# A change to a kernel

A Trainium2 kernel in raw Bass. Each change is traced through the code before it is run; then its result is given, and at the end why.

## The inputs

From the reference program:

~~~python
D_MODEL = 1024
BATCH = 1
SEQ = 512
DEPTH = 2
DEC_BATCH = 1
DEC_SEQ = 32
PAST_LEN = 256
CHUNK = 64
Q_BLOCK = 128
N_MEM = 256
MEM_HEADS = 4
MEM_HEAD = D_MODEL // MEM_HEADS
MEM_SCALE = MEM_HEAD ** -0.5
RG_WIDTH = D_MODEL // 4
RG_BLOCKS = 4
RG_BLOCK = RG_WIDTH // RG_BLOCKS
CONV_W = 4
LRU_C = 8.0
RW_HEADS = 4
RW_HEAD = 64
RW_WIDTH = RW_HEADS * RW_HEAD
RW_DECAY_LORA = 32
RW_A_LORA = 32
RW_G_LORA = 64
RW_IN = 3 * RW_WIDTH + RW_DECAY_LORA + RW_A_LORA + RW_G_LORA
RW_SPLITS = [RW_WIDTH, 2 * RW_WIDTH, 3 * RW_WIDTH, 3 * RW_WIDTH + RW_DECAY_LORA,
             3 * RW_WIDTH + RW_DECAY_LORA + RW_A_LORA]
GN_EPS = 64e-5
L2_EPS = 1e-12
MLA_HEADS = 8
QK_NOPE = 64
QK_ROPE = 32
V_HEAD = 64
Q_LORA = 256
KV_LORA = 128
MLA_IN = Q_LORA + KV_LORA + QK_ROPE
MLA_WIDTH = MLA_HEADS * V_HEAD
MLA_SCALE = (QK_NOPE + QK_ROPE) ** -0.5
ROPE_BASE = 10000.0
MIX_IN = 2 * RG_WIDTH + RW_IN + MLA_IN
MIX_SPLITS = [RG_WIDTH, 2 * RG_WIDTH, 2 * RG_WIDTH + RW_IN]
EPS = 1e-6
~~~

The reference program's inputs, by name, type and shape:

~~~text
x_prompt: float32 [1, 512, 1024]
x_sample: float32 [1, 32, 1024]
state_rg_conv: float32 [2, 1, 3, 256]
state_rg_h: float32 [2, 1, 256]
state_rw_shift: float32 [2, 1, 896]
state_rw_wkv: float32 [2, 1, 4, 64, 64]
cache_mla_ckv: float32 [2, 1, 256, 128]
cache_mla_krope: float32 [2, 1, 256, 32]
cache_mem_k: float32 [2, 1, 256, 4, 256]
cache_mem_v: float32 [2, 1, 256, 4, 256]
mem_prompt: float32 [1, 256, 1024]
norm_mix: float32 [2, 1024]
w_in: float32 [2, 1024, 1824]
rg_conv_w: float32 [2, 4, 256]
rg_conv_b: float32 [2, 256]
rg_wa: float32 [2, 4, 64, 64]
rg_ba: float32 [2, 256]
rg_wx: float32 [2, 4, 64, 64]
rg_bx: float32 [2, 256]
rg_lambda: float32 [2, 256]
rw_mu: float32 [2, 896]
rw_w0: float32 [2, 256]
rw_w2: float32 [2, 32, 256]
rw_a0: float32 [2, 256]
rw_a2: float32 [2, 32, 256]
rw_g2: float32 [2, 64, 256]
rw_k_k: float32 [2, 256]
rw_k_a: float32 [2, 256]
rw_r_k: float32 [2, 4, 64]
rw_gn_w: float32 [2, 256]
rw_gn_b: float32 [2, 256]
mla_q_norm: float32 [2, 256]
mla_kv_norm: float32 [2, 128]
mla_w_uq: float32 [2, 256, 8, 96]
mla_w_uk: float32 [2, 128, 8, 64]
mla_w_uv: float32 [2, 128, 8, 64]
w_out: float32 [2, 1024, 1024]
norm_mem: float32 [2, 1024]
norm_mem_kv: float32 [2, 1024]
mem_w_q: float32 [2, 1024, 4, 256]
mem_w_k: float32 [2, 1024, 4, 256]
mem_w_v: float32 [2, 1024, 4, 256]
mem_w_o: float32 [2, 4, 256, 1024]
norm_ffn: float32 [2, 1024]
ffn_w1: float32 [2, 1024, 4096]
ffn_w2: float32 [2, 4096, 1024]
norm_final: float32 [1024]
~~~

## The kernel

This version passes the check below. Parts that the changes do not touch are left out, as marked.

~~~python
import numpy as np
import concourse.bass as bass
from concourse import mybir
from contextlib import ExitStack
DEPTH, SEQ, DEC, PAST, D = 2, 512, 32, 256, 1024
T = SEQ + DEC
HALF = T // 2
KT = D // 128
MEM, MHEADS = 256, 4
RG_COLS, CONV = 2, 4
RGW = (CONV - 1) + SEQ + (CONV - 1) + DEC
XCW = RGW - (CONV - 1)
XH = XCW // 2 + 1
RWT = 7
RWW = 1 + SEQ + 1 + DEC
CH = 64
GRP = 128
NG = SEQ // GRP + 1
FR = NG * GRP
HEADS, NOPE, ROPE = 8, 64, 32
QKD = NOPE + ROPE
KEYS = T + PAST
MLA_SCALE = float(QKD) ** -0.5
MEM_SCALE = 256.0 ** -0.5
FF = 32
EPS, GN_EPS, L2_EPS = 1e-6, 64e-5, 1e-12
EXP_HALF = float(np.exp(-0.5))
GELU_C = float(np.sqrt(2.0 / np.pi))
NEG = -1e30
VEC = {}
# ... lines 31 to 37 left out
NV = _n
LW = {}
# ... lines 40 to 44 left out
NLW = _n
CST = {}
_n = 0
for _name, _w in (("ident", 128), ("ones", 128), ("bones", 128), ("mask2", 256), ("lev", 6 * 128),
                  ("lev1t", 128), ("cos", T), ("sin", T), ("reset", GRP), ("maskq", 128), ("maskk", 128), ("g_final", 8)):
    CST[_name] = _n
    _n += _w
NCST = _n
N_IN = 15
STREAM = [(st, i) for st, n in (("in", N_IN), ("out", 8), ("mk", 8), ("mv", 8), ("mq", 8), ("mo", 8)) for i in range(n)]
for _g in (0, 1, 2, 3, 4):
    if _g < 4:
        STREAM += [("f1", 8 * _g + i) for i in range(8)]
    if _g > 0:
        STREAM += [("f2", 8 * (_g - 1) + i) for i in range(8)]
NT = len(STREAM)
TILE = {t: i for i, t in enumerate(STREAM)}
RING = 3
SPLIT = 3
EVAC_ENGINE = {st: "act" if st in ("mk", "mv") else "dve" for st, _ in STREAM}
EVACUATED = [t for t in STREAM if t[0] != "mv" or t[1] % 2]
EVAC_PER_LAYER = {e: sum(EVAC_ENGINE[t[0]] == e for t in EVACUATED) for e in ("act", "dve")}
RUNS = [(0, N_IN), (N_IN, NT + N_IN), (NT + N_IN, 2 * NT)]
def evac_value(layer, tile):
    eng = EVAC_ENGINE[STREAM[tile][0]]
    return eng, layer * EVAC_PER_LAYER[eng] + sum(
        EVAC_ENGINE[t[0]] == eng and t in EVACUATED for t in STREAM[:tile + 1])
OUTS = [("y_out", (128, 8, T)), ("last_out", (DEPTH, 128, 30)), ("wkv_out", (DEPTH, 128, 2, 2, 128)),
        ("ckv_out", (DEPTH, 128, T)), ("kr_out", (DEPTH, ROPE, T)),
        ("memk_out", (DEPTH, 128, 8, MEM)), ("memv_out", (DEPTH, 128, 2, D))]
UNITS = [(h, b) for h in range(HEADS) for b in range(5)]
PIECES = [(0, 256), (256, 512), (512, T)]
USES = [("v", j) for j in range(5)] + [("p", 3), ("p", 4), ("v", 5), ("v", 6), ("p", 0), ("p", 1), ("p", 2)]
for _u, (_h, _b) in enumerate(UNITS):
    USES.append(("s", _u))
    if _h + 1 < HEADS:
        USES.append(("p", 5 * (_h + 1) + _b))
MUNITS = [(h, b) for h in range(MHEADS) for b in range(5)]
MEM_STEPS = [("", 0)] * 18
for _u, (_h, _b) in enumerate(MUNITS):
    MEM_STEPS += [("score", _u), ("turn", _u - 1) if _u else ("", 0),
                  ("weigh", 4 * (_h - 1) + _b) if _h and _b < 4 else ("", 0)] + [("", 0)] * (_b == 4)
MEM_STEPS += [("turn", len(MUNITS) - 1)] + [("weigh", 4 * MHEADS - 4 + _i) for _i in range(4)]
NSTATE = 2 * NG - 1
PER_LAYER = {
    "sq_ready": 24, "sq_added": 21, "rms_sum": 3, "rms_rstd": 3, "h_hi": 40, "h_ready": 40,
    "frames_zeroed": 1, "rows_kept": 2,
    "rg_conv": 1, "rg_z": 4, "rg_gates": 1, "rg_gelu_in": 1, "rg_gelu": 1, "rg_ix": 1, "rg_ln": 1, "rg_q": 1,
    "rg_sq": 1, "rg_done": 1,
# ... lines 94 to 108 left out
def build(nc, wall, lw_d, vec_d, cst_d, x_d, mem_d, mks_d, mvs_d, outs):
    F32, F32R = mybir.dt.float32, mybir.dt.float32r
    ALU = mybir.AluOpType
    ACT = mybir.ActivationFunctionType
    AX = mybir.AxisListType.X
    ctx = ExitStack()
    with ctx:
        base = nc.sbuf_base + -nc.sbuf_base % 32
        def place(name, col, shape, dtype):
            return nc.alloc_sbuf_tensor_at(name, shape, dtype, offset=base + 4 * col)
        def sem(name):
            return ctx.enter_context(nc.semaphore(name))
        ARENA = 53200
        col = {}
        def carve(at, limit, **shapes):
            got = []
            for name, shape in shapes.items():
                col[name] = at
                got.append(place(name, at, (128,) + shape, F32)[(slice(None),) * (len(shape) + 1)])
                at += int(np.prod(shape))
                at += -at % 8
            assert at <= limit, (at, limit)
            col["end"] = at
            return got
        xT, hT, ring, lw, vec, derv, cst, rs, stat, last_rows, mrs = carve(
            0, ARENA, xT=(8, T), hT=(8, T), ring=(RING, 8, 128), lw=(NLW,), vec=(DEPTH, NV), derv=(DEPTH, 12),
            cst=(NCST,), rs=(T,), stat=(64,), last_rows=(30,), mrs=(MEM,))
        FIX = col["end"]
# ... lines 137 to 140 left out
        MIX = FIX + 8 * T + 2 * SPLIT * 1024
# ... lines 142 to 150 left out
        en1, en, ep, ee, bf, be, LG, MG, X, XT, P, TT, Rt, yl, rf, AR, BE, KE, S, Vm, Wm, Ym = carve(
            FIX, MIX, en1=(2, 128), en=(2, 128), ep=(2, 128), ee=(2, 128), bf=(2, 128), be=(2, 128),
            LG=(4, 256), MG=(4, 256), X=(4, 128), XT=(4, 128), P=(4, 128), TT=(4, 128), Rt=(4, 128), yl=(2, 128),
# ... lines 154 to 158 left out
        yrw = hT[:, 2:4, :]
        e1, e2 = hT[:, 4:6, :], hT[:, 6:8, :]
        mem32, = carve(MIX, ARENA, mem32=(8, MEM))
        msq, = carve(col["kk"], col["cq"], msq=(2, MEM))
        memL = place("memL", MIX, [128, 8, MEM], F32R)
        memH = place("memH", MIX + 8 * MEM, [128, 8, MEM], F32R)
        oT, mq, mks, mvs, mkp, mvp, mP, mPT, sq = carve(
            MIX, ARENA, oT=(8, T), mq=(8, T), mks=(8, MEM), mvs=(2, D), mkp=(8, MEM), mvp=(2, D), mP=(3, 256),
            mPT=(2, 2, T), sq=(2, T))
        hid, = carve(MIX, col["sq"], hid=(2, 8, T))
        hidL = place("hidL", MIX, [128, 2, 8, T], F32R)
        hidH = place("hidH", MIX + 16 * T, [128, 2, 8, T], F32R)
        PS = ctx.enter_context(nc.psum_tensor("PS", [128, 8 * 512], F32))
        def C(name, a, b, rows=slice(0, 128)):
            return cst[rows, CST[name] + a:CST[name] + b]
        def V(l, name, i=0):
            return vec[:, l, VEC[name] + i:VEC[name] + i + 1]
        def W(name, a, b, rows=slice(0, 128)):
            return lw[rows, LW[name] + a:LW[name] + b]
        def bc(ap, n):
            return ap.unsqueeze(1).to_broadcast([128, n, ap.shape[-1]])
        def plain(ap):
            return ap.bitcast(F32)
        def pair(ap, n=2):
            return ap.rearrange("p (a b) -> p a b", a=n)
        ident, ones, bones = (C(n, 0, 128) for n in ("ident", "ones", "bones"))
# ... lines 185 to 187 left out
        def K(i):
            return stat[:, i:i + 1]
        def Q(q, n=T):
            return PS[:, q * 1024 + 512 - (n + 1) // 2:q * 1024 + 512 - (n + 1) // 2 + n]
        def bank(i, a=0, b=512):
            return PS[:, i * 512 + a:i * 512 + b]
        w_load = [sem(f"w_load{i}") for i in range(RING)]
        pe_done = sem("pe_done")
        w_hi, w_lo = sem("w_hi"), sem("w_lo")
        evac = {"act": sem("evac_act"), "dve": sem("evac_dve")}
        vec_ld, cst_ld, x_ld = sem("vec_ld"), sem("cst_ld"), [sem(f"x_ld{i}") for i in range(4)]
        lw_ld, mem_ld, tokens_ld = sem("lw_ld"), sem("mem_ld"), sem("tokens_ld")
# ... lines 200 to 205 left out
        before = dict(sq_ready=8, sq_added=7, rms_sum=1, rms_rstd=1)
        def at(l, name, i=1):
            return before.get(name, 0) + l * PER_LAYER[name] + i
        def tile_no(l, st, i=0):
            return l * NT + TILE[(st, i)]
        def wait_tile(e, l, st, i):
            e.wait_ge(pe_done, tile_no(l, st, i) + 1)
        def wait_evac(e, l, st, i):
            eng, v = evac_value(l, TILE[(st, i)])
            e.wait_ge(evac[eng], v)
        def bank_of(use):
            return 4 + USES.index(use) % 2
        def values(j):
            return av[:, (j + 2) % 7, :]
        def wait_bank(e, l, use):
# ... lines 221 to 231 left out
            else:
                e.wait_ge(s["k_out"], at(l, "k_out", 2 * (n // 5) + n % 5 - 2))
        def in_turn(*programs):
            left = list(programs)
            while left:
                left = [p for p in left if next(p, "end") != "end"]
        def values_bank(l, i):
            return 6 if i // 2 % 2 else 2 * (tile_no(l, "mv") % 2)
        def split_now(n):
            return any(a + 2 <= n < b for a, b in RUNS)
        block = ctx.enter_context(nc.Block())
        @block.sync
        def _(e):
            def load(n):
                if n >= RING:
                    e.wait_ge(w_lo, n - RING + 1)
                e.dma_start(ring[:, n % RING, :, :].rearrange("p a b -> p (a b)"),
                            wall[n // NT, n % NT]).then_inc(w_load[n % RING], 16)
            e.dma_start(vec[:, :, :], vec_d).then_inc(vec_ld, 16)
            load(0)
            for i in range(4):
                e.dma_start(xT[:, 2 * i:2 * i + 2, :], x_d[:, 2 * i:2 * i + 2, :]).then_inc(x_ld[i], 16)
            load(1)
            e.dma_start(cst[:, :], cst_d).then_inc(cst_ld, 16)
            for n in range(2, DEPTH * NT):
                load(n)
            for k in range(8):
                e.wait_ge(y_ready, k + 1)
                e.dma_start(outs["y_out"][:, k, :], hT[:, k, :]).then_inc(stored["y"], 16)
            e.wait_ge(stored["y"], 16 * 8)
        @block.gpsimd
        def _(e):
            def put(kind, out, src):
                e.dma_start(out, src).then_inc(stored[kind], 16)
            def add_squares(r):
                for k in range(1, 8):
                    e.wait_ge(s["sq_ready"], 8 * r + k + 1)
                    if k > 1:
                        e.wait_ge(s["sq_added"], 7 * r + k - 1)
                    e.tensor_tensor(sq[:, 0, :], sq[:, 0, :], sq[:, 1, :], ALU.add).then_inc(s["sq_added"], 1)
            add_squares(0)
            e.dma_start(lw[:, :], lw_d[0]).then_inc(lw_ld, 16)
            for l in range(DEPTH):
                if l:
                    e.wait_ge(pe_done, l * NT)
                    e.wait_ge(stored["last"], 16 * l)
                e.memset(xs[:, :, T:FR], 0.0)
                e.memset(ell[:, :, T:FR], 0.0)
                e.memset(bneg[:, :, T:FR], 0.0)
                e.memset(kk[:, :, T:FR], 0.0)
                wait_evac(e, l, "in", N_IN - 1)
                for m in (AR, BE, KE):
                    e.memset(m, 0.0)
# ... lines 285 to 291 left out
                e.wait_ge(s["rg_done"], at(l, "rg_done"))
                e.tensor_copy(pair(last_rows[:, 26:30]), rh[:, :, SEQ - 1:T:DEC]).then_inc(s["rows_kept"], 1)
                e.wait_ge(s["rows_kept"], at(l, "rows_kept", 2))
                put("last", outs["last_out"][l], last_rows[:, :])
# ... lines 296 to 317 left out
                        e.wait_ge(msq_ready, k + 1)
                        if k > 1:
                            e.wait_ge(msq_added, k - 1)
                        e.tensor_tensor(msq[:, 0, :], msq[:, 0, :], msq[:, 1, :], ALU.add).then_inc(msq_added, 1)
                wait_tile(e, l, "out", 0)
                e.wait_ge(stored["latent"], 32 * (l + 1))
                if l + 1 < DEPTH:
                    e.dma_start(lw[:, :], lw_d[l + 1]).then_inc(lw_ld, 16)
                e.dma_start(mks[:, :, :], mks_d[l]).then_inc(mem_ld, 16)
                e.dma_start(mvs[:, :, :], mvs_d[l]).then_inc(mem_ld, 16)
                add_squares(3 * l + 1)
                wait_evac(e, l, "mk", 7)
                put("mem", outs["memk_out"][l], mkp)
                wait_evac(e, l, "mv", 7)
                put("mem", outs["memv_out"][l], mvp)
                add_squares(3 * l + 2)
                add_squares(3 * l + 3)
            for kind, n in (("last", 1), ("wkv", 2), ("latent", 2), ("mem", 2)):
                e.wait_ge(stored[kind], 16 * n * DEPTH)
        @block.tensor
        def _(e):
            def mm(out, a, b, start=True, stop=True):
                return e.matmul(out, lhsT=a, rhs=b, start=start, stop=stop)
            def halves(out, a, b, start=True, stop=True, n=T):
                h = (n + 1) // 2
                mm(out[:, 0:h], a, b[:, 0:h], start, stop)
                return mm(out[:, h:n], a, b[:, h:n], start, stop)
            def rms(r):
                e.wait_ge(s["sq_added"], 7 * (r + 1))
                halves(Q(2), ones, sq[:, 0, :]).then_inc(s["rms_sum"], 1)
            def three(product, out, a, b, first, last):
                product(out, a[0], b[0], first, False)
                product(out, a[0], b[1], False, False)
                return product(out, a[1], b[0], False, last)
            def dense(*args, **kw):
                for _ in dense_steps(*args, **kw):
                    pass
            def dense_steps(l, st, group=None, h_from=0):
                for i in range(*((0, {"in": N_IN}.get(st, 8)) if group is None else (8 * group, 8 * group + 8))):
                    t = TILE[(st, i)]
                    n = l * NT + t
                    slot = n % SPLIT
                    e.wait_ge(w_lo, n + 1)
                    if n >= 2:
                        eng, v = evac_value((n - 2) // NT, (n - 2) % NT)
                        e.wait_ge(evac[eng], v)
                    if st == "f2" and i % 8 == 0:
                        e.wait_ge(s["hid_lo"], at(l, "hid_lo", i + 8))
                    out = Q(n % 2)
                    if st == "mv":
                        w = [p[:, slot].rearrange("p (a b) n -> p a (b n)", b=2) for p in (wH, wL)]
                        for m in range(2):
                            for k in range(4 * (i % 2), 4 * (i % 2) + 4):
                                last = three(mm, bank(values_bank(l, i) + m, 0, 256),
                                             [p[:, k, 128 * m:128 * m + 128] for p in (memH, memL)],
                                             [p[:, k % 4, :] for p in w], k == 0, k == 7)
                        last.then_inc(pe_done, 1)
                        continue
                    for k in range(8):
                        w = [p[:, slot, k, :] for p in (wH, wL)]
                        if st == "mk":
                            last = three(mm, bank(2 * (n % 2), 0, MEM), w, [p[:, k, :] for p in (memH, memL)],
                                         k == 0, k == 7)
                        elif st == "f2":
                            last = three(halves, out, w, [p[:, i // 8 % 2, k, :] for p in (hidH, hidL)],
                                         k == 0, k == 7)
                        else:
                            if i == 0:
                                e.wait_ge(s["h_ready"], at(l, "h_ready", h_from + k + 1))
                            last = three(halves, out, w, [p[:, k, :] for p in (hH, hL)], k == 0, k == 7)
                        if k == 7:
                            last.then_inc(pe_done, 1)
                        yield
                    if (st, i) == ("in", 0):
                        rms(3 * l)
                    if (st, i) == ("in", 12):
                        e.wait_ge(s["lat_sq"], at(l, "lat_sq"))
                        for t in range(2):
                            halves(Q(2), ones, lat_sq[:, t, :], t == 0, t == 1)
                        halves(Q(3), ones, lat_sq[:, 2, :]).then_inc(s["lat_sum"], 1)
                    if (st, i) == ("out", 1) and l == 0:
                        e.wait_ge(msq_added, 7)
                        mm(bank(6, 0, MEM), ones, msq[:, 0, :]).then_inc(mem_sum, 1)
                    if (st, i) == ("mk", 3):
                        rms(3 * l + 1)
                    if (st, i) == ("f1", 0):
                        rms(3 * l + 2)
            e.wait_ge(cst_ld, 16)
            for l in range(DEPTH):
                dense(l, "in", h_from=0)
                e.wait_ge(lw_ld, 16 * (l + 1))
                e.wait_ge(s["rg_conv"], at(l, "rg_conv"))
                wait_evac(e, l, "in", N_IN - 1)
                e.wait_ge(s["lat_rstd"], at(l, "lat_rstd"))
                for g, name in enumerate(("wa", "wx")):
# ... lines 413 to 430 left out
                    def turn_tokens(g):
                        e.wait_ge(s["factors"], at(l, "factors", g + 1))
                        for t in range(2):
                            e.transpose(bank(0, 128 * t, 128 * t + 128), xs[:, 4 + t, GRP * g:GRP * g + GRP], ident)
                            e.transpose(bank(0, 256 + 128 * t, 384 + 128 * t), af[:, t, :], ident)
                            e.transpose(bank(1, 128 * t, 128 * t + 128), be[:, t, :], ident)
                            last = e.transpose(bank(1, 256 + 128 * t, 384 + 128 * t), ke[:, t, :], ident)
                        last.then_inc(s["tok_T"], 1)
# ... lines 439 to 483 left out
                        def both(m, t):
                            return m[:, t, :].rearrange("p (a b) -> p a b", a=3)[:, 0:3:2, :]
# ... lines 486 to 628 left out
                    mm(bank(bank_of(("v", n)))[0:src.shape[-1], :], src, W("uv", 0, 512)).then_inc(s["v_mm"], 1)
                e.wait_ge(s["rg_done"], at(l, "rg_done"))
                in_turn(recurrence(), attention())
                dense(l, "out", h_from=8)
                e.wait_ge(s["memn"], at(l, "memn"))
                dense(l, "mk")
                dense(l, "mv")
                def attention_mem():
                    for kind, n in MEM_STEPS:
                        if kind == "score":
                            u, (h, b) = n, MUNITS[n]
                            if u == 0:
                                wait_evac(e, l, "mv", 7)
                                e.wait_ge(mem_ld, 32 * (l + 1))
                            if b == 0:
                                wait_evac(e, l, "mq", 2 * h + 1)
                            if u >= 2:
                                e.wait_ge(s["m_exp"], at(l, "m_exp", u - 1))
                            m = 128 if b < 4 else DEC
                            keys = mkp if b < 4 else mks
                            for j in range(2):
                                last = mm(bank(4 + u % 2, 0, MEM)[0:m, :], mq[:, 2 * h + j, 128 * b:128 * b + m],
                                          keys[:, 2 * h + j, :], j == 0, j == 1)
                            last.then_inc(s["m_score"], 1)
                        elif kind == "turn":
                            u, m = n, 128 if MUNITS[n][1] < 4 else DEC
                            e.wait_ge(s["m_norm"], at(l, "m_norm", u + 1))
                            if u:
                                e.wait_ge(s["m_T_out"], at(l, "m_T_out", u))
                            for j in range(2):
                                last = e.transpose(bank(6, 128 * j, 128 * j + m),
                                                   mP[0:m, u % 2, 128 * j:128 * j + 128], ident[0:m, 0:m])
                            last.then_inc(s["m_T"], 1)
                        elif kind == "weigh":
                            h, i = n // 4, n % 4 // 2
                            va, a, b = ((mvp, 0, SEQ), (mvs, SEQ, T))[n % 2]
                            e.wait_ge(s["m_T_out"], at(l, "m_T_out", 5 * h + 5))
                            if n:
                                e.wait_ge(s["m_o"], at(l, "m_o", n))
                            for j in range(2):
                                last = mm(bank(7, 0, b - a), va[:, j, 256 * h + 128 * i:256 * h + 128 * i + 128],
                                          mPT[:, h % 2, j, a:b], j == 0, j == 1)
                            last.then_inc(s["m_pv"], 1)
                        yield
                in_turn(dense_steps(l, "mq", h_from=16), attention_mem())
                dense(l, "mo", h_from=24)
                for g in range(5):
                    if g < 4:
                        dense(l, "f1", g, h_from=32)
                    if g:
                        dense(l, "f2", g - 1)
            rms(3 * DEPTH)
        @block.scalar
        def _(e):
            steps = 0
            def act(out, in_, f, **kw):
                return e.activation(out, in_, f, **kw)
            def link(ins):
                nonlocal steps
                steps += 1
                ins.then_inc(astep, 1)
                e.wait_ge(astep, steps)
            def split(n):
                e.wait_ge(w_load[n % RING], 16 * (n // RING + 1))
                if n >= SPLIT:
                    e.wait_ge(pe_done, n - SPLIT + 1)
                act(wH[:, n % SPLIT], ring[:, n % RING], ACT.Copy).then_inc(w_hi, 1)
            def ahead(l, st, i):
                n = tile_no(l, st, i) + 2
                if split_now(n):
                    split(n)
            def square(r, k):
                if k == 0 and r:
                    e.wait_ge(s["rms_sum"], r)
                if k > 1:
                    e.wait_ge(s["sq_added"], 7 * r + k - 1)
                act(sq[:, min(k, 1), :], xT[:, k, :], ACT.Square).then_inc(s["sq_ready"], 1)
            def rstd(r):
                e.wait_ge(s["rms_sum"], r + 1)
                link(act(rs, Q(2), ACT.Ln, scale=1.0 / D, bias=K(C_EPS)))
                act(rs, rs, ACT.Exp, scale=-0.5).then_inc(s["rms_rstd"], 1)
            def scaled_hi(l, gain, k):
                act(hH[:, k, :], xT[:, k, :], ACT.Copy, scale=V(l, gain, k)).then_inc(s["h_hi"], 1)
            def mixed_hi(src, k):
                act(hH[:, k, :], src[:, k, :], ACT.Copy).then_inc(s["h_hi"], 1)
# ... lines 714 to 722 left out
            for l in range(DEPTH):
# ... lines 724 to 774 left out
                def decays(g):
                    e.wait_ge(s["decay_cum"], at(l, "decay_cum", g + 1))
                    act(stat[:, 24 + 4 * (g % 2):28 + 4 * (g % 2)], Lc.rearrange("p a (c n) -> p (a c) n", c=2)[:, :, CH - 1], ACT.Exp,
                        scale=-1.0)
                    act(ep, Lc, ACT.Exp)
                    act(ee, le, ACT.Exp)
                    link(act(en1, dm, ACT.Exp, scale=-1.0))
                    act(en, Lc, ACT.Exp, scale=-1.0).then_inc(s["decay_exp"], 1)
                def recurrence():
                    def tokens_out(g):
                        e.wait_ge(s["tok_T"], at(l, "tok_T", g + 1))
                        for t in range(2):
                            act(Vm[:, t, :].rearrange("p (a b) -> p a b", a=3)[:, 0:3:2, :],
                                pair(bank(0, 128 * t, 128 * t + 128)), ACT.Copy)
                            act(Rt[:, 2 * t:2 * t + 2, 0:64], pair(bank(0, 256 + 128 * t, 384 + 128 * t)), ACT.Copy)
                        for c in range(2):
                            act(BE[rows_of[c], :, c, :], pair(bank(1, 0, 256))[rows_of[c]], ACT.Copy)
                            last = act(KE[rows_of[c], :, c, :], pair(bank(1, 256, 512))[rows_of[c]], ACT.Copy)
                        last.then_inc(s["tok_out"], 1)
# ... lines 794 to 833 left out
                def nope_out(n):
                    h, p = n // 5, n % 5
                    if h >= 2:
                        e.wait_ge(s["a_score"], at(l, "a_score", 5 * (h - 1)))
                    e.wait_ge(s["q_mm"], at(l, "q_mm", 3 * h + p + 1))
                    a, b = PIECES[p]
                    act(aq[0:64, h % 2, a:b], bank(bank_of(("p", n)), 0, b - a)[0:64, :],
                        ACT.Copy).then_inc(s["nope_out"], 1)
                def keys_out(n):
                    h = n // 5
                    if h >= 2:
                        e.wait_ge(s["a_score"], at(l, "a_score", 5 * (h - 1)))
                    e.wait_ge(s["k_mm"], at(l, "k_mm", 2 * h + n % 5 - 2))
                    a, b = (0, SEQ) if n % 5 == 3 else (SEQ, KEYS)
                    act(ak[0:64, h % 2, a:b], bank(bank_of(("p", n)), 0, b - a)[0:64, :],
                        ACT.Copy).then_inc(s["k_out"], 1)
                def turned_out(u):
                    h, b = UNITS[u]
                    e.wait_ge(s["a_T"], at(l, "a_T", u + 1))
                    if b < 4:
                        last = act(aPT[:, u % 2, 0:128 * b + 128], bank(6, 0, 128 * b + 128), ACT.Copy)
                    else:
                        act(aPT[0:DEC, u % 2, 0:DEC], bank(6, 0, DEC)[0:DEC, :], ACT.Copy)
                        last = act(pair(aPT[:, u % 2, 128:384])[:, :, 0:DEC],
                                   pair(bank(6, 128, 384))[:, :, 0:DEC], ACT.Copy)
                    last.then_inc(s["a_T_out"], 1)
                def head_out(u):
                    h, b = UNITS[u]
                    n = 128 if b < 4 else DEC
                    e.wait_ge(s["a_pv"], at(l, "a_pv", u + 1))
                    rows = rows_of[h % 2]
                    act(hT[rows, 4 + h // 2, 128 * b:128 * b + n], bank(7, 0, n)[rows, :],
                        ACT.Copy).then_inc(s["a_o"], 1)
# ... lines 867 to 888 left out
                for kind, j in USES[:9]:
# ... lines 890 to 895 left out
                    e.wait_ge(s["v_mm"], at(l, "v_mm", j + 1))
                    act(values(j)[0:n, :], bank(bank_of(("v", j)))[0:n, :], ACT.Copy).then_inc(s["v_out"], 1)
                e.wait_ge(s["frames_zeroed"], at(l, "frames_zeroed"))
                decays(0)
# ... lines 900 to 904 left out
                for i in range(8):
# ... lines 906 to 915 left out
                        act(mrs, mrs, ACT.Exp, scale=-0.5).then_inc(mem_rstd, 1)
                    if i == 5:
                        e.wait_ge(s["mem_scaled"], at(l, "mem_scaled"))
                        act(memH[:, :, :], mem32, ACT.Copy).then_inc(s["mem_hi"], 1)
                    wait_evac(e, l, "out", i)
                    square(3 * l + 1, i)
                for st in ("mk", "mv"):
                    for i in range(8):
                        ahead(l, st, i)
                        if st == "mk":
                            if i == 0:
                                wait_tile(e, l, "out", 7)
                            scaled_hi(l, "g_mem", i)
                        if (st, i) == ("mv", 3):
                            rstd(3 * l + 1)
                        if st == "mv" and i % 2 == 0:
                            continue
                        wait_tile(e, l, st, i)
                        if st == "mk":
                            act(mkp[:, i, :], bank(2 * (tile_no(l, st, i) % 2), 0, 256),
                                ACT.Copy).then_inc(evac["act"], 1)
                        else:
                            o = values_bank(l, i) * 512
                            act(mvp[:, :, 128 * i - 128:128 * i + 128], pair(PS[:, o:o + 1024])[:, :, 0:256],
                                ACT.Copy).then_inc(evac["act"], 1)
                def queries_mem():
                    for i in range(8):
                        for k in range(8):
                            if k == 0:
                                ahead(l, "mq", i)
                            yield
                def attention_mem():
                    for kind, n in MEM_STEPS:
                        if kind == "score":
                            u, m = n, 128 if MUNITS[n][1] < 4 else DEC
                            e.wait_ge(s["m_max"], at(l, "m_max", u + 1))
                            act(mP[0:m, u % 2, :], bank(4 + u % 2, 0, MEM)[0:m, :], ACT.Exp, scale=MEM_SCALE,
                                bias=stat[0:m, 18 + u % 2:19 + u % 2],
                                accum_out=stat[0:m, 20 + u % 2:21 + u % 2]).then_inc(s["m_exp"], 1)
                        elif kind == "turn":
                            u, (h, b) = n, MUNITS[n]
                            m = 128 if b < 4 else DEC
                            e.wait_ge(s["m_T"], at(l, "m_T", u + 1))
                            act(mPT[:, h % 2, :, 128 * b:128 * b + m], pair(bank(6, 0, 256))[:, :, 0:m],
                                ACT.Copy).then_inc(s["m_T_out"], 1)
                        elif kind == "weigh":
                            a, b = ((0, SEQ), (SEQ, T))[n % 2]
                            e.wait_ge(s["m_pv"], at(l, "m_pv", n + 1))
                            act(oT[:, n // 2, a:b], bank(7, 0, b - a), ACT.Copy).then_inc(s["m_o"], 1)
                        yield
                in_turn(queries_mem(), attention_mem())
# ... lines 967 to 970 left out
                for i in range(8):
                    ahead(l, "mo", i)
                    if i == 7:
                        wait_tile(e, l, "mo", 7)
                        for k in range(7):
                            scaled_hi(l, "g_ffn", k)
                    wait_evac(e, l, "mo", i)
                    square(3 * l + 2, i)
                scaled_hi(l, "g_ffn", 7)
# ... lines 980 to 998 left out
        def _(e):
            steps = 0
            def link(ins):
                nonlocal steps
                steps += 1
                ins.then_inc(vstep, 1)
                e.wait_ge(vstep, steps)
            tt, stt, ts = e.tensor_tensor, e.scalar_tensor_tensor, e.tensor_scalar
            def split(n):
                e.wait_ge(w_hi, n + 1)
                tt(wL[:, n % SPLIT], ring[:, n % RING], plain(wH[:, n % SPLIT]), ALU.subtract).then_inc(w_lo, 1)
            def ahead(l, st, i):
                n = tile_no(l, st, i) + 2
                if split_now(n):
                    split(n)
            def scaled_lo(l, h_from, gain, k):
                e.wait_ge(s["h_hi"], at(l, "h_hi", h_from + k + 1))
                stt(hL[:, k, :], xT[:, k, :], V(l, gain, k), plain(hH[:, k, :]), ALU.mult, ALU.subtract)\
                    .then_inc(s["h_ready"], 1)
            def mixed_lo(l, h_from, src, k):
                e.wait_ge(s["h_hi"], at(l, "h_hi", h_from + k + 1))
                tt(hL[:, k, :], src[:, k, :], plain(hH[:, k, :]), ALU.subtract).then_inc(s["h_ready"], 1)
            def take_tile(l, st, i):
                wait_tile(e, l, st, i)
                return Q(tile_no(l, st, i) % 2)
            def residual(l, st, i):
                ps = take_tile(l, st, i)
                k = i % 8
                if i >= 8:
                    wait_evac(e, l, st, i - 8)
                tt(xT[:, k, :], ps, xT[:, k, :], ALU.add).then_inc(evac["dve"], 1)
# ... lines 1030 to 1054 left out
            for l in range(DEPTH):
# ... lines 1056 to 1151 left out
                def columns(g):
                    return slice(GRP * g, GRP * g + GRP)
                def decay_sums(g):
                    for t in range(2):
                        ins = e.tensor_tensor_scan(Lc[:, t, :], C("reset", 0, GRP), ell[:, t, columns(g)], 0.0,
                                                   ALU.mult, ALU.add)
                    link(ins)
                    tt(dm, Lc, ell[:, :, columns(g)], ALU.subtract)
                    end = chunks(Lc)[:, :, CH - 1:CH].to_broadcast([128, 4, CH])
                    tt(chunks(le), chunks(Lc), end, ALU.subtract).then_inc(s["decay_cum"], 1)
                def factors(g):
                    e.wait_ge(s["decay_exp"], at(l, "decay_exp", g + 1))
                    cols = columns(g)
                    tt(be, bneg[:, :, cols], ee, ALU.mult)
                    tt(ke, xs[:, 2:4, cols], ee, ALU.mult)
                    tt(af, kk[:, :, cols], en1, ALU.mult).then_inc(s["factors"], 1)
                def masked(g):
                    cols = columns(g)
                    tt(bf, bneg[:, :, cols], ep, ALU.mult)
                    tt(kf, xs[:, 2:4, cols], ep, ALU.mult)
                    e.wait_ge(s["factors"], at(l, "factors", g + 1))
                    for h in range(2):
                        e.tensor_copy(AR[rows_of[h], h:4:2, 0:128], af[rows_of[h]])
                        ins = tt(AR[rows_of[h], h:4:2, 128:256], xs[rows_of[h], 0:2, cols], en[rows_of[h]], ALU.mult)
                    ins.then_inc(s["masked"], 1)
                def rho_factor(g):
                    tt(rf, xs[:, 0:2, columns(g)], en, ALU.mult)
                def recurrence():
                    for g in range(NG):
                        mask2 = bc(C("mask2", 0, 256), 4)
                        LT = LG[:, :, 0:128]
# ... lines 1183 to 1249 left out
                def queries_out(n):
                    h, p = n // 5, n % 5
                    if h >= 2:
                        e.wait_ge(s["a_score"], at(l, "a_score", 5 * (h - 1)))
                    i = 3 * h + p + 1
                    e.wait_ge(s["q_mm"], at(l, "q_mm", i))
                    a, b = PIECES[p]
                    q, ps = aq[:, h % 2, a:b], bank(bank_of(("p", n)), 0, b - a)
                    tt(q[rope, :], ps[rope, :], C("cos", a, b, rope), ALU.mult)
                    tt(rs[rope, a:b], ps[swap, :], C("sin", a, b, swap), ALU.mult).then_inc(s["q_read"], 1)
                    e.wait_ge(s["q_read"], at(l, "q_read", i))
                    tt(q[rope, :], q[rope, :], rs[rope, a:b], ALU.add).then_inc(s["q_out"], 1)
                def maximum(u, name, n, nk, scale, scores):
                    e.wait_ge(s[name + "_score"], at(l, name + "_score", u + 1))
                    link(e.reduce_max(stat[0:n, 16 + u % 2:17 + u % 2], bank(scores, 0, nk)[0:n, :], AX))
                    ts(stat[0:n, 18 + u % 2:19 + u % 2], stat[0:n, 16 + u % 2:17 + u % 2], -scale, None,
                       ALU.mult).then_inc(s[name + "_max"], 1)
                def normalise(u, name, p, n, nk):
                    e.wait_ge(s[name + "_exp"], at(l, name + "_exp", u + 1))
                    r = stat[0:n, 22 + u % 2:23 + u % 2]
                    link(e.reciprocal(r, stat[0:n, 20 + u % 2:21 + u % 2]))
                    m = p[0:n, u % 2, 0:nk]
                    ts(m, m, r, None, ALU.mult).then_inc(s[name + "_norm"], 1)
                def size(b):
                    return (128, 128 * b + 128) if b < 4 else (DEC, KEYS - SEQ)
# ... lines 1275 to 1302 left out
                            ins = stt(mem32[:, k, :], mem32[:, k, :], V(l, "g_memkv", k), mrs, ALU.mult, ALU.mult)
                        ins.then_inc(s["mem_scaled"], 1)
                    if i == 6:
                        e.wait_ge(s["mem_hi"], at(l, "mem_hi"))
                        tt(memL[:, :, :], mem32, plain(memH[:, :, :]), ALU.subtract).then_inc(s["memn"], 1)
                    residual(l, "out", i)
                for st in ("mk", "mv"):
                    for i in range(8):
                        ahead(l, st, i)
                        if st == "mk":
                            scaled_lo(l, 16, "g_mem", i)
                e.wait_ge(s["rms_rstd"], 3 * l + 2)
                def queries_mem():
                    for i in range(8):
                        for k in range(8):
                            if k == 0:
                                ahead(l, "mq", i)
                            if k == 7:
                                ps = take_tile(l, "mq", i)
                                tt(mq[:, i, :], ps, rs, ALU.mult).then_inc(evac["dve"], 1)
                            yield
                def attention_mem():
                    for kind, n in MEM_STEPS:
                        m = 128 if MUNITS[n][1] < 4 else DEC
                        if kind == "score":
                            maximum(n, "m", m, MEM, MEM_SCALE, 4 + n % 2)
                        elif kind == "turn":
                            normalise(n, "m", mP, m, MEM)
                        yield
# ... lines 1332 to 1340 left out
                def hid_lo(i):
                    e.wait_ge(s["hid_hi"], at(l, "hid_hi", i + 1))
                    g, k = i // 8 % 2, i % 8
                    tt(hidL[:, g, k, :], hid[:, g, k, :], plain(hidH[:, g, k, :]), ALU.subtract)\
                        .then_inc(s["hid_lo"], 1)
                for g in range(5):
                    if g < 4:
                        for i in range(8 * g, 8 * g + 8):
# ... lines 1349 to 1353 left out
                            ps, m = take_tile(l, "f1", i), hid[:, g % 2, i % 8, :]
                            tt(m, ps, rs, ALU.mult).then_inc(evac["dve"], 1)
                            wait_evac(e, l, "f1", i)
                            stt(m, m, 0.0, m, ALU.max, ALU.mult).then_inc(s["hid_sq"], 1)
# ... lines 1358 to 1372 left out
_VECTORS = {"g_mix": "norm_mix", "g_mem": "norm_mem", "g_memkv": "norm_mem_kv", "g_ffn": "norm_ffn",
# ... lines 1374 to 1380 left out
    def put(name, a, rows=slice(0, 128)):
        c[rows, CST[name]:CST[name] + a.shape[1]] = a
    i = np.arange(128)
    row, col = i[:, None], i[None, :]
# ... lines 1385 to 1406 left out
def kernel(**inputs):
# ... lines 1408 to 1411 left out
    L = DEPTH
    def rows(m):
        return np.moveaxis(m.reshape((-1, 128) + m.shape[1:]), 0, 1)
    vec = np.zeros((128, L, NV), f)
# ... lines 1416 to 1420 left out
    lw = np.zeros((L, 128, NLW), f)
    def put(name, at, m, r=slice(0, 128)):
        lw[:, r, LW[name] + at:LW[name] + at + m.shape[-1]] = m
# ... lines 1424 to 1437 left out
    st = a["state_rw_wkv"][:, 0].transpose(0, 1, 3, 2)
# ... lines 1439 to 1474 left out
    ins = [nc.dram_tensor(k, v.shape, F32, kind="ExternalInput").ap() for k, v in arrays.items()]
    outs = {k: nc.dram_tensor(k, shape, F32, kind="ExternalOutput").ap() for k, shape in OUTS}
# ... lines 1477 to 1480 left out
    last = o["last_out"]
# ... lines 1482 to 1490 left out
    mk = o["memk_out"].transpose(0, 3, 2, 1).reshape(L, 1, MEM, 4, 256)
    mv = o["memv_out"].transpose(0, 2, 1, 3).reshape(L, 1, MEM, 4, 256)
# ... lines 1493 to 1496 left out
~~~

## The check

Each version is built for the chip and then run in the instruction-level simulator with its race detector on. The run must end, and the outputs must be finite and agree with the reference within bounds. A version can fail by a data race, a semaphore race, a deadlock, NaN or inf, wrong values, a read of memory that it has not written, or a refusal by the build. The simulator fills memory that was never written with NaN and refuses most reads of bytes that still belong to an earlier tile.

## Change 1, to the kernel above

~~~diff
--- before.py
+++ after.py
@@ -1,6 +1,7 @@
 import numpy as np
 import concourse.bass as bass
 from concourse import mybir
+import itertools
 from contextlib import ExitStack
 DEPTH, SEQ, DEC, PAST, D = 2, 512, 32, 256, 1024
 T = SEQ + DEC
@@ -51,7 +52,7 @@
     _n += _w
 NCST = _n
 N_IN = 15
-STREAM = [(st, i) for st, n in (("in", N_IN), ("out", 8), ("mk", 8), ("mv", 8), ("mq", 8), ("mo", 8)) for i in range(n)]
+STREAM = [(st, i) for st, n in (("in", N_IN), ("out", 8), ("mk", 8), ("mq", 8), ("mv", 8), ("mo", 8)) for i in range(n)]
 for _g in (0, 1, 2, 3, 4):
     if _g < 4:
         STREAM += [("f1", 8 * _g + i) for i in range(8)]
@@ -80,11 +81,24 @@
     if _h + 1 < HEADS:
         USES.append(("p", 5 * (_h + 1) + _b))
 MUNITS = [(h, b) for h in range(MHEADS) for b in range(5)]
-MEM_STEPS = [("", 0)] * 18
-for _u, (_h, _b) in enumerate(MUNITS):
-    MEM_STEPS += [("score", _u), ("turn", _u - 1) if _u else ("", 0),
-                  ("weigh", 4 * (_h - 1) + _b) if _h and _b < 4 else ("", 0)] + [("", 0)] * (_b == 4)
-MEM_STEPS += [("turn", len(MUNITS) - 1)] + [("weigh", 4 * MHEADS - 4 + _i) for _i in range(4)]
+def _mem_steps():
+    steps = []
+    for u, (h, b) in enumerate(MUNITS):
+        if b == 0:
+            steps += [("", 0)] * (16 * h + 18 - len(steps))
+        steps += [("score", u), ("turn", u - 1) if u else ("", 0), ("", 0)]
+    steps.append(("turn", len(MUNITS) - 1))
+    free = [i for i, (kind, _) in enumerate(steps) if not kind]
+    for n in range(4 * MHEADS):
+        ready = 64 + 8 * (n // 4 + 1) + 1 + 2 * (n % 4)
+        slot = next((i for i in free if i >= ready), None)
+        if slot is None:
+            steps += [("", 0)] * (ready - len(steps)) + [("weigh", n)]
+        else:
+            steps[slot] = ("weigh", n)
+        free = [i for i in free if slot is not None and i > slot]
+    return steps
+MEM_STEPS = _mem_steps()
 NSTATE = 2 * NG - 1
 PER_LAYER = {
     "sq_ready": 24, "sq_added": 21, "rms_sum": 3, "rms_rstd": 3, "h_hi": 40, "h_ready": 40,
@@ -236,9 +250,11 @@
             while left:
                 left = [p for p in left if next(p, "end") != "end"]
         def values_bank(l, i):
-            return 6 if i // 2 % 2 else 2 * (tile_no(l, "mv") % 2)
+            return 2 * ((tile_no(l, "mv") + i // 2) % 2)
         def split_now(n):
             return any(a + 2 <= n < b for a, b in RUNS)
+        def turned(h):
+            return mPT[:, h, :, :] if h < 2 else mq[:, 2 * h - 4:2 * h - 2, :]
         block = ctx.enter_context(nc.Block())
         @block.sync
         def _(e):
@@ -358,7 +374,11 @@
                     n = l * NT + t
                     slot = n % SPLIT
                     e.wait_ge(w_lo, n + 1)
-                    if n >= 2:
+                    if st == "mv" and i == 2:
+                        wait_evac(e, l, "mq", 7)
+                    elif st == "mv" and i >= 4:
+                        wait_evac(e, l, "mv", i - 3 - i % 2)
+                    elif n >= 2:
                         eng, v = evac_value((n - 2) // NT, (n - 2) % NT)
                         e.wait_ge(evac[eng], v)
                     if st == "f2" and i % 8 == 0:
@@ -366,12 +386,14 @@
                     out = Q(n % 2)
                     if st == "mv":
                         w = [p[:, slot].rearrange("p (a b) n -> p a (b n)", b=2) for p in (wH, wL)]
-                        for m in range(2):
-                            for k in range(4 * (i % 2), 4 * (i % 2) + 4):
+                        for k in range(4 * (i % 2), 4 * (i % 2) + 4):
+                            for m in range(2):
                                 last = three(mm, bank(values_bank(l, i) + m, 0, 256),
                                              [p[:, k, 128 * m:128 * m + 128] for p in (memH, memL)],
                                              [p[:, k % 4, :] for p in w], k == 0, k == 7)
-                        last.then_inc(pe_done, 1)
+                            if k % 4 == 3:
+                                last.then_inc(pe_done, 1)
+                            yield
                         continue
                     for k in range(8):
                         w = [p[:, slot, k, :] for p in (wH, wL)]
@@ -632,15 +654,14 @@
                 dense(l, "out", h_from=8)
                 e.wait_ge(s["memn"], at(l, "memn"))
                 dense(l, "mk")
-                dense(l, "mv")
                 def attention_mem():
                     for kind, n in MEM_STEPS:
                         if kind == "score":
                             u, (h, b) = n, MUNITS[n]
                             if u == 0:
-                                wait_evac(e, l, "mv", 7)
                                 e.wait_ge(mem_ld, 32 * (l + 1))
                             if b == 0:
+                                wait_evac(e, l, "mk", 2 * h + 1)
                                 wait_evac(e, l, "mq", 2 * h + 1)
                             if u >= 2:
                                 e.wait_ge(s["m_exp"], at(l, "m_exp", u - 1))
@@ -663,14 +684,15 @@
                             h, i = n // 4, n % 4 // 2
                             va, a, b = ((mvp, 0, SEQ), (mvs, SEQ, T))[n % 2]
                             e.wait_ge(s["m_T_out"], at(l, "m_T_out", 5 * h + 5))
+                            wait_evac(e, l, "mv", 2 * h + 1)
                             if n:
                                 e.wait_ge(s["m_o"], at(l, "m_o", n))
                             for j in range(2):
                                 last = mm(bank(7, 0, b - a), va[:, j, 256 * h + 128 * i:256 * h + 128 * i + 128],
-                                          mPT[:, h % 2, j, a:b], j == 0, j == 1)
+                                          turned(h)[:, j, a:b], j == 0, j == 1)
                             last.then_inc(s["m_pv"], 1)
                         yield
-                in_turn(dense_steps(l, "mq", h_from=16), attention_mem())
+                in_turn(itertools.chain(dense_steps(l, "mq", h_from=16), dense_steps(l, "mv")), attention_mem())
                 dense(l, "mo", h_from=24)
                 for g in range(5):
                     if g < 4:
@@ -919,30 +941,31 @@
                         act(memH[:, :, :], mem32, ACT.Copy).then_inc(s["mem_hi"], 1)
                     wait_evac(e, l, "out", i)
                     square(3 * l + 1, i)
-                for st in ("mk", "mv"):
-                    for i in range(8):
-                        ahead(l, st, i)
-                        if st == "mk":
-                            if i == 0:
-                                wait_tile(e, l, "out", 7)
-                            scaled_hi(l, "g_mem", i)
-                        if (st, i) == ("mv", 3):
-                            rstd(3 * l + 1)
-                        if st == "mv" and i % 2 == 0:
-                            continue
-                        wait_tile(e, l, st, i)
-                        if st == "mk":
-                            act(mkp[:, i, :], bank(2 * (tile_no(l, st, i) % 2), 0, 256),
-                                ACT.Copy).then_inc(evac["act"], 1)
-                        else:
-                            o = values_bank(l, i) * 512
-                            act(mvp[:, :, 128 * i - 128:128 * i + 128], pair(PS[:, o:o + 1024])[:, :, 0:256],
-                                ACT.Copy).then_inc(evac["act"], 1)
+                for i in range(8):
+                    ahead(l, "mk", i)
+                    if i == 0:
+                        wait_tile(e, l, "out", 7)
+                    scaled_hi(l, "g_mem", i)
+                    if i == 5:
+                        rstd(3 * l + 1)
+                    wait_tile(e, l, "mk", i)
+                    act(mkp[:, i, :], bank(2 * (tile_no(l, "mk", i) % 2), 0, 256),
+                        ACT.Copy).then_inc(evac["act"], 1)
                 def queries_mem():
                     for i in range(8):
                         for k in range(8):
                             if k == 0:
                                 ahead(l, "mq", i)
+                            yield
+                    for i in range(8):
+                        for k in range(4):
+                            if k == 0:
+                                ahead(l, "mv", i)
+                            if k == 3 and i % 2:
+                                wait_tile(e, l, "mv", i)
+                                o = values_bank(l, i) * 512
+                                act(mvp[:, :, 128 * i - 128:128 * i + 128], pair(PS[:, o:o + 1024])[:, :, 0:256],
+                                    ACT.Copy).then_inc(evac["act"], 1)
                             yield
                 def attention_mem():
                     for kind, n in MEM_STEPS:
@@ -956,7 +979,7 @@
                             u, (h, b) = n, MUNITS[n]
                             m = 128 if b < 4 else DEC
                             e.wait_ge(s["m_T"], at(l, "m_T", u + 1))
-                            act(mPT[:, h % 2, :, 128 * b:128 * b + m], pair(bank(6, 0, 256))[:, :, 0:m],
+                            act(turned(h)[:, :, 128 * b:128 * b + m], pair(bank(6, 0, 256))[:, :, 0:m],
                                 ACT.Copy).then_inc(s["m_T_out"], 1)
                         elif kind == "weigh":
                             a, b = ((0, SEQ), (SEQ, T))[n % 2]
@@ -1306,11 +1329,9 @@
                         e.wait_ge(s["mem_hi"], at(l, "mem_hi"))
                         tt(memL[:, :, :], mem32, plain(memH[:, :, :]), ALU.subtract).then_inc(s["memn"], 1)
                     residual(l, "out", i)
-                for st in ("mk", "mv"):
-                    for i in range(8):
-                        ahead(l, st, i)
-                        if st == "mk":
-                            scaled_lo(l, 16, "g_mem", i)
+                for i in range(8):
+                    ahead(l, "mk", i)
+                    scaled_lo(l, 16, "g_mem", i)
                 e.wait_ge(s["rms_rstd"], 3 * l + 2)
                 def queries_mem():
                     for i in range(8):
@@ -1320,6 +1341,11 @@
                             if k == 7:
                                 ps = take_tile(l, "mq", i)
                                 tt(mq[:, i, :], ps, rs, ALU.mult).then_inc(evac["dve"], 1)
+                            yield
+                    for i in range(8):
+                        for k in range(4):
+                            if k == 0:
+                                ahead(l, "mv", i)
                             yield
                 def attention_mem():
                     for kind, n in MEM_STEPS:
~~~

### Trace

1. The hunks, in order.
 - `import itertools` is added.
 - `STREAM`: `mq` now precedes `mv`, which changes `TILE` and weight slots.
 - `MEM_STEPS` is rebuilt by `_mem_steps`.
 - `values_bank` now uses PSUM banks 0-3 only. `turned(h)` uses `mPT` for h<2 and `mq` rows for h=2,3.
 - PE `dense_steps`: new waits for `mv`, k and m loops swapped, and a yield per k.
 - PE memory attention: `dense(l, "mv")` goes, the `mv` 7 wait at u==0 goes, waits on `mk` and `mv` per head are added, and `mv` is chained after `mq`.
 - ACT: `rstd(3 * l + 1)` moves to `mk` 5; `mv` evacuation moves into `queries_mem`; the turn writes `turned(h)`.
 - DVE: `mv` splits move into `queries_mem`.

2. Evacuation counts. `EVACUATED` still drops even `mv`. ACT counts 8 for `mk` then 4 for odd `mv` per layer, in ACT's program order. DVE never evacuates `mv`, so `mq` then `mo` is in order too. The builder of `wall` is left out, so whether it follows the new `STREAM` cannot be read.

3. `MEM_STEPS` by hand. Head h starts at 16h+18: 18, 34, 50, 66, with 15 entries each, so padding is never negative. Unit 19 scores at 78, turn 18 is at 79, and turn 19 is at 81. Free slots from 66 on are 68, 71, 74, 77, 80. Weigh 0 has ready 73 and takes 74; weigh 1 has ready 75 and takes 77; weigh 2 has ready 77 and takes 80. Weigh 3 finds no slot and is appended at 82; weighs 4, 5, 6 go to 83, 84, 85; then 87, 89, 91, 93, 95, and 97 to 103 for the last head.

4. Do rounds deadlock? `mq` takes rounds 0-63 and `mv` tile i takes rounds 64+4i to 64+4i+3 on all three engines. Weigh 0 at 74 waits for `mv` 1, which ACT evacuates at round 71. `mv` 2 at 72 waits for `mq` 7, evacuated at DVE round 63. `mv` 4 at 80 waits `wait_evac(..., i - 3 - i % 2)`, tile 1. `mv` 6 at 88 waits tile 3, from ACT round 79. ACT's split ahead at round 64+4i waits for the tile before i, done on PE in round 64+4i-1. Every wait points to an earlier round, or to the earlier part of the same round. No cycle shows.

5. PSUM reuse. With t0 the number of `mv` 0, pair 0 is in banks 2*(t0%2) and +1, last used by `mq` 6, and `mv` 0 waits for tile n-2 = `mq` 6. Pair 1 takes the banks of `mq` 7, and `mv` 2 waits for that. `mv` 3 waits for `mv` 1, harmlessly. `mo` 0 takes `Q(t0%2)`, the banks of pair 2; its n-2 is `mv` 6, whose count runs through `mv` 5. `mo` 1 waits for `mv` 7. The swapped loops hold two groups open in separate banks (m=0,1), and `start` clears only its own bank, as the Trainium skill's PSUM page says of `first_mm`. That is sound.

6. Does score 0 write bank 4 while `rstd` still reads `Q(2)`, banks 4 and 5? The old `mv` 7 wait covered this. PE now waits for `mq` 1, which DVE evacuates only after `e.wait_ge(s["rms_rstd"], 3 * l + 2)`, after the Ln. `rstd` at `mk` 5 needs the sum that PE issues after `mk` 3, so it is reachable. Closed.

7. `turned(2)` is `mq[:, 0:2, :]`, first written by turn 10 at step 54. Its last readers are the scores of head 0, earlier on PE than the transpose whose `m_T` ACT waits for. `turned(3)` overwrites `mq[:, 2:4, :]`, read by head 1's scores, all earlier too. DVE's `mq` writes precede those scores. Closed.

8. The moved `mv` matmuls now read `memH` and `memL` during attention. Who else owns those bytes? `memL = place("memL", MIX, ...)` has 8*256 = 2048 columns: MIX+0 to 2048. `memH` is MIX+2048 to 4096. The carve of `oT` also starts at `MIX`, with 8*544 = 4352 columns. So `oT` covers both operands completely. ACT writes it in `act(oT[:, n // 2, a:b], bank(7, 0, b - a), ACT.Copy)`. Formerly `wait_evac(e, l, "mv", 7)` at score 0 kept every such write behind every `mv` read; that wait has gone, and the replacement is only `wait_evac(e, l, "mv", 2 * h + 1)`.

9. First trip: weigh 0, round 74, writes `oT[:, 0, 0:512]`, which is `memL` k=0 and 1. PE's reads of those in `mv` 2 were rounds 72 and 73, before the matmul giving `m_pv`, so that pair is ordered. `mv` 4 reads k=0 in round 80, after PE's weigh 1 waited `m_o` 1: ordered, but the contents are now attention output rather than the low part of the memory. `mvp` is therefore wrong from pair 2 on.

10. Is some pair unordered as well? Weigh 1 (round 77) writes columns 512-544. PE's weigh 2 waits `m_o` 2 before `mv` 4 k=2, so that is ordered. Weigh 2 (round 80) writes `oT[:, 1, 0:512]`, columns 544-1056: parts of `memL` k=2 and k=4, and all of k=3. PE issues weigh 2, then in round 81 `mv` 4 k=1 and turn 19, then in round 82 the dense part first: `mv` 4 k=2 reads `memL` columns 512-768. Between them PE waits only for `m_norm` 20 and `m_T_out` 19. `m_T_out` 19 comes from turn 18, ACT step 79, before weigh 2's copy. `m_norm` 20 depends on `m_exp` 20, ACT step 78. The wait for `m_o` 3 belongs to weigh 3, after k=2 in round 82. Nothing orders ACT's write with PE's read of 544-768. The engines run independently and the Trainium skill's overview calls unsynchronised access to the same memory a real hazard. This is a data race on every schedule as far as ordering is concerned.

11. Later steps repeat it: weighs 3 to 7 write on through columns 1056 to 2176 while `mv` 5 and 7 still read those parts of `memL`, and into `memH` too. The GpSimd waits for `mk` 7 and `mv` 7 before the stores still match their tiles.

12. Ranking. Two consequences share one cause, `oT` lying over `memL` and `memH`: an unordered SBUF access in layer 0 at round 82, and wrong `mvp` values from the ordered overwrites, seen only when outputs are compared. The race detector meets the first while the run is in progress. No earlier deadlock or space fault was found. The forecast is a data race, with wrong values as the alternative.

Verdict before the run: it fails with a data race (chance of passing: 3 in 100).

### Result

The version read memory that it had not written, or went out of bounds.

~~~text
RuntimeError: Attempt to read data for sbuf tensor memL_113 (id: 70) accessed memory that's potentially conflicting with
  - oT_115 (line 132, 
~~~

## Trying a fix

Step 9 found it: `memL_113` is the tensor read, by `mv` 4, and `oT_115` the one written over it by weigh 0. The message is cut after line 132. A repair must hold every weigh until `mv` 7; moving `oT` needs space that the printed lines do not show.

~~~diff
--- before.py
+++ after.py
@@ -91,5 +91,5 @@
     free = [i for i, (kind, _) in enumerate(steps) if not kind]
     for n in range(4 * MHEADS):
-        ready = 64 + 8 * (n // 4 + 1) + 1 + 2 * (n % 4)
+        ready = 96
         slot = next((i for i in free if i >= ready), None)
         if slot is None:
~~~

The `mv` tiles take rounds 64 to 95. No free slot reaches 96, so weigh n lands at step 96 + n, behind every read of `memL` and `memH` on PE. Scores and turns still run beside `mv`, and `turned(h)` keeps all four heads until then. All waits still point backwards. The remaining risks are left-out lines: the builder of `wall` may not follow `STREAM`, and the later `mvp` store may meet `hidH`. Chance of passing: 82 in 100.

The patched version passed the check.

The pass confirms that holding the weighs behind `mv` 7 removes the refusal; the patched version was not run on a chip. The patch cures the fault with more order than needed. "A repair must hold every weigh until `mv` 7" is false: weighs 0 and 1 write columns 0 to 543, last read in round 90. Weighs no longer overlap `mv`. The order rests on the literal 96. With the weighs in these rounds, `wait_evac(e, l, "mv", 2 * h + 1)` could name tile 7 and state the order as a wait. That wait alone would not be a repair: in round 74 PE would wait for a tile that it issues only later, and the run would deadlock.

## Why change 1 failed

The deciding rule is the check's own: it refuses most reads of bytes that still belong to another tensor, even where the overwrite is ordered before the read. Before the change, `wait_evac(e, l, "mv", 7)` at `u == 0` held back all memory attention, and so each `oT` write, until the values product was finished.

By the code a chip would be harmed too: attention output replaces the operand and `mvp` comes out wrong (not run).

The trace in hindsight. Steps 8 and 9 found the real cause. Step 9 then treated it only as changed contents, and step 12 ranked it as "seen only when outputs are compared". That assumed that a read through the old name passes silently, although the check states that most such reads are refused. Round 80 also precedes the race that step 10 places in round 82, so the trace's own numbers gave the order.

Step 11 understates the extent. Weighs 8 to 10, in rounds 89 to 93, also write `oT` over `memH` while `mv` 6 and 7 are still being issued; PE issues weigh 11, in round 95, only after the last `mv` 7 matmul. The failing run stopped on the refused read and did not report the race of step 10. The patched version does not have it, because weigh 2 now comes at step 98, after the last `mv` read in round 95.

To carry over. When a change removes a wait that separated two phases, list every pair of names placed on the same columns and find the first read under the old name after a write under the new one. Under this check most such reads are refused if the bytes still belong to the new name, even after an ordered overwrite, before any comparison of values.
